# A change to a kernel

A Trainium2 kernel in raw Bass. Each change is traced through the code before it is run; then its result is given, and at the end why.

## The inputs

From the reference program:

~~~python
D_MODEL = 1024
BATCH = 1
SEQ = 256
DEPTH = 1
N_META = 16
LEAD = 128
N_PAD = LEAD - N_META
M_HEADS = 4
M_HEAD_DIM = D_MODEL // M_HEADS
M_INNER = M_HEADS * M_HEAD_DIM
CONV_W = 4
CHUNK = 64
F_BIAS_LO = 3.0
F_BIAS_HI = 6.0
A_HEADS = 8
A_HEAD_DIM = D_MODEL // (2 * A_HEADS)
A_VDIM = 2 * A_HEAD_DIM
A_INNER = A_HEADS * A_VDIM
Q_BLOCK = 128
N_EXPERTS = 16
N_GROUPS = 4
EXPERTS_PER_GROUP = N_EXPERTS // N_GROUPS
TOP_K = 2
D_EXPERT = D_MODEL
DN_ALPHA = (2 * DEPTH) ** 0.25
DN_BETA = (8 * DEPTH) ** -0.25
LN_EPS = 1e-5
NEG = -1e30
SPLITS = (M_INNER, M_INNER, M_HEADS, M_HEADS, A_INNER, A_INNER, A_INNER, D_MODEL, D_MODEL)
D_IN = 7176
kernel_name = 'hybrid_mlstm_diffattn_groupmoe_block'
~~~

The reference program's inputs, by name, type and shape:

~~~text
x: float32 [1, 256, 1024]
meta_tokens: float32 [16, 1024]
ln_in_g: float32 [1024]
ln_in_b: float32 [1024]
w_in: float32 [1, 1024, 7176]
conv_w: float32 [1, 4, 1024]
conv_b: float32 [1, 1024]
wq_m: float32 [1, 4, 256, 256]
wk_m: float32 [1, 4, 256, 256]
wv_m: float32 [1, 4, 256, 256]
b_i: float32 [1, 4]
b_f: float32 [1, 4]
m_norm_g: float32 [1, 1024]
lam_q1: float32 [1, 64]
lam_k1: float32 [1, 64]
lam_q2: float32 [1, 64]
lam_k2: float32 [1, 64]
a_norm_g: float32 [1, 128]
w_branch_m: float32 [1, 1024, 1024]
w_branch_a: float32 [1, 1024, 1024]
w_out: float32 [1, 1024, 1024]
ln1_g: float32 [1, 1024]
ln1_b: float32 [1, 1024]
ln2_g: float32 [1, 1024]
ln2_b: float32 [1, 1024]
w_router: float32 [1024, 16]
router_bias: float32 [16]
w_gate_e: float32 [1, 16, 1024, 1024]
w_up_e: float32 [1, 16, 1024, 1024]
w_down_e: float32 [1, 16, 1024, 1024]
~~~

## The kernel

This version passes the check below. Parts that the changes do not touch are left out, as marked.

~~~python
import math
from contextlib import ExitStack
import concourse.bass as bass
from concourse import mybir
F32 = mybir.dt.float32
F32R = mybir.dt.float32r
I32 = mybir.dt.int32
BF16 = mybir.dt.bfloat16
ALU = mybir.AluOpType
ACT = mybir.ActivationFunctionType
AX = mybir.AxisListType
P = 128
D = 1024
KB = D // P
META = 16
T = 256
S = META + T
# ... lines 18 to 20 left out
AH, AD, AV = 8, 64, 128
# ... lines 22 to 32 left out
XM, OG, KA, QA, VA, GA, GB, WM, WA = range(9)
COLUMN = {XM: 0, OG: 1024, QA: 2056, KA: 3080, VA: 4104, GA: 5128, GB: 6152}
MATRICES = [XM, OG, "heads", KA, QA, VA, GA, GB, WM, WA, "out"]
PIECES = 2 * KB
NBUF = 4
# ... lines 38 to 56 left out
def build(ctx, nc, x, meta, ln_in_g, ln_in_b, w_in, conv_w, conv_b, wq, wk, wv, b_i, b_f, m_norm_g,
# ... lines 58 to 90 left out
    minus_half = perm("minus_half", [P, 2 * AH])
# ... lines 92 to 94 left out
    chan = perm("chan", [P, 81])
# ... lines 96 to 117 left out
    rinv = perm("rinv", [P, 2, TT, 2])
    ssq, vea, rstda = (nc.alloc_sbuf_tensor_at(n, [P, TT * AH], F32, offset=stats8_at + 64 * i)
                       for i, n in enumerate(("ssq", "vea", "rstda")))
    AHEAD = 144 + S
    ahead_w = nc.alloc_sbuf_tensor_at("ahead_w", [P, AHEAD], BF16, offset=mrow_at)
# ... lines 123 to 130 stand in the diff
    rows_in = at("rows_in", [P, 2, D], F + 12288)
    HB = 4
    hfull = at("hfull", [P, HB, S], F + 55616)
    nmr0 = at("nmr0", [P, 1], F + 59968)
    lamv = at("lamv", [P, 4, AD], F + 23168)
    lamp = at("lamp", [P, 2, AD], F + 24192)
# ... lines 137 to 139 left out
    qm = at("qm", [P, KB, T], F)
# ... lines 141 to 147 left out
    before = at("before", [P, P], F + 39072)
# ... lines 149 to 154 left out
    wgt = at("wgt", [P, 2, 3, T], F + 29248)
# ... lines 156 to 159 left out
    qa = at("qa", [P, KB, T], F + 12288)
    sg = at("sg", [P, KB, T], F + 20480)
    vat = at("vat", [P, KB, S], F + 28672)
    oall = at("oall", [P, TT, D], F + 28672)
    att2 = at("att2", [P, P], F + 37376)
    ka = at("ka", [P, KB, S], F + 38720)
# ... lines 166 to 175 stand in the diff
    mg_hi = at("mg_hi", [P, KB, T], 0, F32R)
    mg_lo = at("mg_lo", [P, KB, T], 8192, F32R)
    h1 = at("h1", [P, TT, D], 17408)
    down_y = (at("down_y0", [P, 2, D], F + 8192), at("down_y1", [P, 2, D], F + 24576))
    ht = at("ht", [P, KB, T], F)
# ... lines 181 to 184 left out
    logit_parts = at("logit_parts", [P, T], F + 2048)
# ... lines 186 to 218 left out
    ps = nc.alloc_psum_tensor("ps", [P, 8, 512], F32)
    turned1 = ps[:, 0:4, :].rearrange("p a (b c) -> p (a b) c", c=T)
# ... lines 221 to 245 left out
    s.h_odd = nc.alloc_semaphore("h_odd")
    s.x1_ready = nc.alloc_semaphore("x1_ready")
    s.h_hi = nc.alloc_semaphore("h_hi")
    s.h_lo = nc.alloc_semaphore("h_lo")
    s.wif_split = nc.alloc_semaphore("wif_split")
    s.if_done = nc.alloc_semaphore("if_done")
# ... lines 252 to 257 stand in the diff
    s.hp_done = nc.alloc_semaphore("hp_done")
    s.hp_act = nc.alloc_semaphore("hp_act")
    s.conv_first = nc.alloc_semaphore("conv_first")
    s.gates_ready = nc.alloc_semaphore("gates_ready")
# ... lines 262 to 289 left out
    s.o_copied = nc.alloc_semaphore("o_copied")
# ... lines 291 to 293 left out
    s.ya_ready = nc.alloc_semaphore("ya_ready")
    s.ym_t = nc.alloc_semaphore("ym_t")
    s.ym_hi_s = nc.alloc_semaphore("ym_hi_s")
    s.ym_lo_s = nc.alloc_semaphore("ym_lo_s")
# ... lines 298 to 305 stand in the diff
    s.resid_done = nc.alloc_semaphore("resid_done")
    s.var1 = nc.alloc_semaphore("var1")
    s.rstd1 = nc.alloc_semaphore("rstd1")
    s.h1_ready = nc.alloc_semaphore("h1_ready")
# ... lines 310 to 345 left out
    evac = [nc.alloc_semaphore(f"evac_{n}") for n in range(9)]
# ... lines 347 to 352 left out
    META_ROWS = slice(32, 32 + META)
# ... lines 354 to 369 left out
    def piece(section, blk, kh):
        a = slot_of(section)
        return raw[:, a, 4 * kh:4 * kh + 4, bass.ds(blk * P, P)]
    def half_row(section, n):
        half, k = divmod(n, KB)
        if section == "out" and half:
            quarter, pair = divmod(k, 4)
            c0 = 512 + 256 * quarter
            return raw[:, slot_of(section), 2 * pair:2 * pair + 2, c0:c0 + 256]
        return raw[:, slot_of(section), k, 512 * half:512 * half + 512]
    def ring_row(buf, section, n):
        if section == "out" and n >= KB:
            return buf[:, n % NBUF, :].rearrange("p (a c) -> p a c", c=256)
        return buf[:, n % NBUF, :]
    OUT_PART = ((0, 512), (512, 256), (768, 256))
    def out_bank(part, t):
        return ps[:, 4 + 2 * t + part % 2, 0:OUT_PART[part][1]]
    FIRST_PIECE = {OG: PIECES * OG, "out": OUT_BASE}
# ... lines 388 to 393 stand in the diff
    @block.sync
    def _(sp):
        dram = {WM: w_bm[0], WA: w_ba[0], "out": w_out[0]}
        free = {KA: ("lo", 1), QA: ("lo", 2), VA: ("heads", 0), GA: ("lo", 3), GB: ("lo", 4),
                WM: ("lo", 5), WA: ("lo", 6), "out": ("lo", 7)}
        for j in range(3):
            src = meta if j == 0 else x[0, P * (j - 1):P * j, :]
            sp.dma_start(xt[0:src.shape[0], j, :], src).then_inc((s.x_in0, s.x_in1, s.x_in2)[j], 16)
        sp.wait_ge(s.x_in1, 16)
        for m, what in enumerate(MATRICES):
# ... lines 404 to 418 left out
            if what == "heads":
# ... lines 420 to 422 left out
                continue
            if what in free:
                kind, done = free[what]
                if kind == "lo":
                    sp.wait_ge(s.lo_ready, PIECES * done)
                else:
                    sp.wait_ge(s.hp_done, HEAD_GROUPS)
            for q in range(4):
                if what == XM:
# ... lines 432 to 434 left out
                    continue
                if what in dram:
                    src = rows_of(dram[what], q)
                else:
                    src = rows_of(w_in[0, :, COLUMN[what]:COLUMN[what] + D], q)
                sp.dma_start(raw_quarter(m % 3, q), src).then_inc(raw_in[m % 3][q], 16)
        sp.dma_start(flat(down_x[:]), flat(four_rows(w_down[0, 1], 0))).then_inc(down_x_in, 16)
        for j, (w, done) in enumerate(((w_gate, 8), (w_up, 9), (w_down, 10))):
# ... lines 443 to 448 left out
            sp.wait_ge(s.lo_ready, PIECES * done)
# ... lines 450 to 452 left out
            if j == 0:
                sp.wait_ge(evac[WM], KB + 2)
                sp.dma_start(flat(up_x_right[1][:]), flat(four_rows(w_up[0, 1], 1)[:, 2:4, :])).then_inc(up_x_in[2], 16)
                sp.dma_start(flat(down_y[0][:]), flat(four_rows(w_down[0, 1], 1)[:, 0:2, :])).then_inc(down_y_in[0], 16)
        sp.wait_ge(s.pieces_used, OUT_BASE + PIECES + NBUF)
# ... lines 458 to 541 left out
    def _(pool):
# ... lines 543 to 579 left out
        pool.sem_inc(s.xc_ready, 2)
# ... lines 581 to 598 left out
        pool.tensor_copy(ahead_w[:, META:META + P], ahead_b[:]).then_inc(s.masks_ready, 1)
# ... lines 600 to 617 left out
    def _(act):
# ... lines 619 to 624 left out
        for narrow, wide in ((ident_b, ident), (late_b, late), (ahead_b, ahead), (before_b, before)):
            act.copy(narrow[:], wide[:]).then_inc(s.masks_ready, 1)
        act.wait_ge(s.nmr_ready, 1)
        act.activation(xt[:, 1, :], xt[:, 1, :], ACT.Identity, bias=nmr0[:], scale=rstd[:, 1:2]).then_inc(s.x1_ready, 1)
        def split(section, blk, odd):
            for kh in range(2):
                if section == XM:
                    act.wait_ge(raw_in[0][blk // 2], 16)
                elif isinstance(blk, int) and blk == 0:
                    for q in (2 * kh, 2 * kh + 1):
                        act.wait_ge(raw_in[slot_of(section)][q], 16 * lap_of(section))
                act.wait_ge(s.pieces_used, blk * 2 + (PIECES * section + kh + 1))
# ... lines 637 to 659 stand in the diff
                    split(section, blk + 1, (blk + 1) % 2)
                    evacuate(section, blk, blk % 2)
                    if extra:
                        extra(blk, blk % 2)
            else:
                with act.Fori(0, KB // 2 - 1) as i:
                    for j in range(2):
                        split(section, i * 2 + (j + 1), (j + 1) % 2)
                        evacuate(section, i * 2 + j, j)
                        if extra:
                            extra(i * 2 + j, j)
            split(section, KB - 1, 1)
            evacuate(section, KB - 2, 0)
            if extra:
                extra(KB - 2, 0)
            if following in (OG, "out"):
                split_half_row(following, 0)
                split_half_row(following, 1)
            elif following is not None:
                split(following, 0, 0)
            evacuate(section, KB - 1, 1)
            if extra:
                extra(KB - 1, 1)
        def split_half_row(section, n):
            if n < KB and n % 2 == 0:
                act.wait_ge(raw_in[slot_of(section)][n // 2], 16 * lap_of(section))
            act.wait_ge(s.pieces_used, FIRST_PIECE[section] + n + 1)
            act.copy(ring_row(whi, section, n), half_row(section, n)).then_inc(s.hi_ready, 1)
        def conv_first(blk, odd):
            act.wait_ge(evac[XM], blk + 3)
            act.activation(xc[:, blk, :], xm[:, blk, 0:S], ACT.Identity, bias=chan[:, C_CONVB + blk:C_CONVB + blk + 1],
                           scale=c_conv(0, blk)).then_inc(s.conv_first, 1)
        def conv_sigmoid(behind, odd):
# ... lines 693 to 697 left out
            act.activation(csig[:, odd, :], xc[:, bass.ds(blk, 1), :], ACT.Sigmoid).then_inc(s.conv_sig, 1)
        split(XM, 0, 0)
        def full_half(k):
# ... lines 701 to 703 left out
            act.activation(hfull[:, k % HB, :], ps[:, 4 + k % 4, 0:S], ACT.Identity, bias=chan[:, C_LNB + k:C_LNB + k + 1],
                           scale=chan[:, C_LNG + k:C_LNG + k + 1]).then_inc(s.h_odd, 1)
        def high_half(k):
            act.wait_ge(s.h_odd if k % 2 else s.h_even, k // 2 + 1)
            act.copy(hi_h[:, k, :], hfull[:, k % HB, :]).then_inc(s.h_hi, 1)
# ... lines 709 to 715 left out
        def output_gate(half):
            act.wait_ge(s.pieces_used, PIECES * OG + KB * (half + 1) + NBUF)
            for t in range(TT):
                act.activation(ot[:, t, 512 * half:512 * half + 512], ps[:, OG_BANK[half][t], :], ACT.Sigmoid
                               ).then_inc(evac[OG], 1)
        act.wait_ge(s.hres_ready, TT)
        for blk in range(KB):
# ... lines 723 to 725 left out
            if blk == 0:
                act.wait_ge(s.gates_in, 48)
                act.copy(wif_parts[:, :, 0:MH], wif[:, :, MH:2 * MH]).then_inc(s.wif_split, 1)
                act.copy(wif_parts[:, :, 32:32 + MH], wif[:, :, 0:MH]).then_inc(s.wif_split, 1)
# ... lines 730 to 738 left out
        for g in range(16):
# ... lines 740 to 744 left out
            if g % 2 == 0:
                act.copy(qm[:, g // 2, :], ps[:, 4 + g % 4, 0:T]).then_inc(s.hp_act, 1)
            else:
                act.mul(km[:, g // 2, :], ps[:, 4 + g % 4, 0:S], MD ** -0.5).then_inc(s.hp_act, 1)
            if g == 3:
                act.wait_ge(s.scan_e, 1)
                act.activation(scan[:, 1, SCAN:], gtmp[:, 1, :], ACT.Exp, scale=-1.0).then_inc(s.act, 1)
# ... lines 752 to 758 left out
        for v in range(8):
# ... lines 760 to 767 left out
            act.copy(vm[:, st, h, 0:MD], ps[:, 4 + v % 4, 0:MD]).then_inc(s.hp_act, 1)
# ... lines 769 to 779 left out
        def keep_values(g):
# ... lines 781 to 784 left out
            act.copy(va[rows, st, 512 * half:512 * half + 512], ps[0:n, VA_BANK[g], :]).then_inc(s.va_ready, 1)
# ... lines 786 to 789 left out
        stream(VA, GA, left_values)
        def softmax_exp(h):
# ... lines 792 to 795 left out
            for t, (c0, n) in ((1, (144, S)), (0, (0, 144))):
                for half in range(2):
                    last = act.activation(ea[:, h % 2, half, c0:c0 + n], ps[:, 4 + 2 * (h % 2) + half, c0:c0 + n],
# ... lines 799 to 801 left out
        def squares(h):
            act.wait_ge(s.o_copied, h + 1)
            for t in range(TT):
                if h + t:
                    act.wait_ge(s.o_squared, TT * h + t)
                act.activation(junk[:], oall[:, t, P * h:P * h + P], ACT.Square,
                               accum_out=ssq[:, t * AH + h:t * AH + h + 1]).then_inc(s.o_squared, 1)
# ... lines 809 to 812 left out
        split(GA, 1, 1)
        softmax_exp(1)
        for h in range(AH):
# ... lines 816 to 818 left out
            act.copy(att[:], ps[:, 0, 0:3 * P]).then_inc(s.at_act, 1)
            if h + 2 < KB:
                split(GA, h + 2, h % 2)
            elif h + 2 == KB:
                split(GB, 0, 0)
            evacuate(GA, h, h % 2)
            if h + 2 < AH:
                softmax_exp(h + 2)
# ... lines 827 to 844 stand in the diff
                act.wait_ge(s.merged_s, blk + 3)
                act.copy(mg_hi[:, blk, :], merged[:, blk, :]).then_inc(s.mg_hi_s, 1)
        stream(WA, "out", merged_hi)
        merged_hi(KB, 0)
        for n in range(2, PIECES):
            split_half_row("out", n)
        act.activation(table_load[:], neglam[0:1, :], ACT.Exp)
        for b in range(4):
            act.wait_ge(s.ht_t1, b + 1)
            act.copy(ht[:, 2 * b:2 * b + 2, :], turned1[:, 2 * b:2 * b + 2, :]).then_inc(s.ht_ready, 1)
        act.wait_ge(s.ht_t1, 5)
        act.copy(logit_parts[:], ps[:, 0, 0:T]).then_inc(s.ht_ready, 1)
# ... lines 857 to 861 left out
        for t in range(TT):
            act.activation(h1[:, t, :], h1[:, t, :], ACT.Identity, bias=nmr[:, t:t + 1],
                           scale=rstd[:, t:t + 1]).then_inc(s.h1_ready, 1)
        act.wait_ge(s.gath_done, 1)
        act.copy(xsb[:], ps[:, B_GATH, :]).then_inc(s.xsb_ready, 1)
        act.wait_ge(s.units_ready, 1)
        count = act.value_load(total[:], min_val=NE, max_val=UNITS - 2)
        with act.Fori(0, count) as u:
            act.wait_ge(s.gate_used, u * 4 + 4)
            act.activation(hs[:], ps[:, B_GATE, :], ACT.Sigmoid).then_inc(s.gsig_ready, 1)
            act.wait_ge(s.gath_done, u + 2)
            act.copy(xsb[:], ps[:, B_GATH, :]).then_inc(s.xsb_ready, 1)
            act.wait_ge(s.ht_done, u + 1)
            act.copy(hid[:], ps[:, B_HT, :].rearrange("p (a c s) -> p a c s", c=2, s=SLOTS)).then_inc(s.hid_ready, 1)
            act.wait_ge(s.down_used, u * 4 + 4)
            act.wait_ge(s.wpt_ready, u * 2 + 3)
            act.activation(z_hi[:], ps[:, B_Z, :], ACT.Identity, scale=slot_weight[:]).then_inc(s.z_ready, 1)
# ... lines 879 to 882 left out
        act.mul(tail_sums[:, 1:2], tail_sums[:, 0:1], -1.0 / D).then_inc(s.tail_sum, 1)
# ... lines 884 to 887 left out
    def _(dve):
# ... lines 889 to 899 left out
        def tile_norm(j):
            n = rows[j]
            dve.tensor_scalar(xt[0:n, j, :], xt[0:n, j, :], mv[0:n, j, 0:1], rstd[0:n, j:j + 1],
                              ALU.subtract, ALU.mult).then_inc(s.xn_ready, 1)
# ... lines 904 to 922 left out
        dve.tensor_copy(chan[:], ps[:, 3, 0:81]).then_inc(s.chan_ready, 1)
# ... lines 924 to 926 left out
        own(dve.tensor_scalar(chan[:, C_AG:C_AG + 1], chan[:, C_AG:C_AG + 1], 1.0 - LAM_INIT, None, ALU.mult))
        def full_half(k):
            dve.wait_ge(s.ht_t, k + 1)
            dve.tensor_scalar(hfull[:, k % HB, :], ps[:, 4 + k % 4, 0:S], chan[:, C_LNG + k:C_LNG + k + 1],
                              chan[:, C_LNB + k:C_LNB + k + 1], ALU.mult, ALU.add).then_inc(s.h_even, 1)
        def low_half(k):
            dve.wait_ge(s.h_hi, k + 1)
            dve.tensor_tensor(lo_h[:, k, :], hfull[:, k % HB, :], hi_h[:, k, :].bitcast(F32),
                              ALU.subtract).then_inc(s.h_lo, 1)
        def split(section, blk, odd):
            for kh in range(2):
                b = 2 * odd + kh
                dve.wait_ge(s.hi_ready, blk * 2 + (PIECES * section + kh + 1))
                dve.tensor_tensor(wlo[:, b, :].rearrange("p (k c) -> p k c", c=P), piece(section, blk, kh),
# ... lines 941 to 992 stand in the diff
            elif following is not None:
                split(following, 0, 0)
            close(KB - 1, 1)
        def split_half_row(section, n):
            dve.wait_ge(s.hi_ready, FIRST_PIECE[section] + n + 1)
            dve.tensor_tensor(ring_row(wlo, section, n), half_row(section, n), ring_row(whi, section, n).bitcast(F32),
                              ALU.subtract).then_inc(s.lo_ready, 1)
        def conv(last_blk, odd):
# ... lines 1001 to 1004 left out
            for w in range(1, CONV):
                for b, blk in enumerate(pair):
                    if w > 1:
                        dve.wait_ge(s.dve, own.n - 1 + (w == CONV - 1 and b == 1))
                    ins = dve.scalar_tensor_tensor(out=xc[:, bass.ds(blk, 1), :], in0=xm[:, bass.ds(blk, 1), w:w + S],
                                                   scalar=c_conv(w, blk), in1=xc[:, bass.ds(blk, 1), :],
# ... lines 1011 to 1039 left out
        dve.wait_ge(evac[XM], KB + 2)
        for blk in range(KB):
# ... lines 1042 to 1044 left out
            if blk == 0:
# ... lines 1046 to 1050 left out
                dve.sem_inc(s.wif_split, 1)
# ... lines 1052 to 1076 left out
        dve.tensor_copy(qm[:, 2, :], ps[:, 4, 0:T]).then_inc(s.hp_act, 1)
# ... lines 1078 to 1083 left out
        def prefix(src, dst, op):
            step = 1
            while step < S:
# ... lines 1087 to 1089 left out
                src, dst, step = dst, src, 2 * step
# ... lines 1091 to 1100 left out
        dve.scalar_tensor_tensor(out=gtmp[:, 1, :], in0=scan[:, b_at, SCAN:], scalar=-1.0, in1=mrow[:],
                                 op0=ALU.mult, op1=ALU.subtract).then_inc(s.gates_ready, 1)
# ... lines 1103 to 1115 left out
        dve.tensor_copy(at_col[META_ROWS, 2, :], ps[0:META, B_AUX, 8:12]).then_inc(s.aux_ready, 1)
# ... lines 1117 to 1146 left out
        dve.wait_ge(evac[OG], 2 * TT)
# ... lines 1148 to 1159 left out
        def head_norm(blk, odd):
            dve.wait_ge(s.rstd8_ready, 1)
            h1_ = hh8[:, bass.ds(blk, 1), :].rearrange("p a b -> p (a b)")
            dve.tensor_scalar(h1_, h1_, mv8[:, bass.ds(blk, 1), 0], rstd8[:, bass.ds(blk, 1)],
                              ALU.subtract, ALU.mult).then_inc(s.hn_ready, 1)
        stream(KA, QA, head_stats, per=1)
# ... lines 1166 to 1185 left out
        def row_max(h):
            dve.wait_ge(s.s_done, h + 1)
            b = 4 + 2 * (h % 2)
            for t, (c0, n) in enumerate(((0, 144), (144, S))):
                last = dve.tensor_reduce(nmax[:, h % 2, t, :], ps[:, b:b + 2, c0:c0 + n], AX.X, ALU.max, negate=True)
            last.then_inc(s.nmax_done, 1)
        def combine(h):
# ... lines 1193 to 1199 left out
            for t, (c0, n) in enumerate(((0, 144), (144, S))):
                ins = dve.scalar_tensor_tensor(out=ea[:, e, 0, c0:c0 + n], in0=ea[:, e, 1, c0:c0 + n],
                                               scalar=rinv[:, e, t, 1:2], in1=ea[:, e, 0, c0:c0 + n],
# ... lines 1203 to 1207 left out
        def take_output(h):
            dve.wait_ge(s.av_done, h + 1)
            for t in range(TT):
                ins = dve.tensor_scalar(oall[:, t, P * h:P * h + P], ps[:, t, 3 * P:4 * P],
                                        rinv[:, h % 2, t, 0:1], None, ALU.mult)
                if t:
                    ins.then_inc(s.o_copied, 1)
# ... lines 1215 to 1219 left out
        split(GA, 1, 1)
        for h in range(AH):
            dve.wait_ge(s.tr_done, h + 1)
            dve.tensor_copy(att2[0:META, :], ps[0:META, 1, 0:P]).then_inc(s.at_dve, 1)
            dve.tensor_copy(att2[META_ROWS, :], ps[0:META, 1, P:2 * P]).then_inc(s.at_dve, 1)
            if h + 1 < AH:
                combine(h + 1)
            if h + 2 < AH:
                row_max(h + 2)
            if h + 2 < KB:
# ... lines 1230 to 1235 stand in the diff
            some = slice(n0, n0 + n)
# ... lines 1237 to 1258 stand in the diff
                dve.tensor_scalar(vea[:], ssq[:], 1.0 / AV, EPS, ALU.mult, ALU.add).then_inc(s.vara, 1)
                dve.wait_ge(s.o_copied, AH)
# ... lines 1261 to 1277 stand in the diff
        def residual_part(t, part):
            c0, n = OUT_PART[part]
            dve.scalar_tensor_tensor(out=h1[:, t, c0:c0 + n], in0=hres[:, t, c0:c0 + n], scalar=ALPHA, in1=out_bank(part, t),
                                     op0=ALU.mult, op1=ALU.add).then_inc(s.resid_done, 1)
        def stats_part(t, part):
            c0, n = OUT_PART[part]
            dve.wait_ge(s.resid_done, TT * part + t + 1)
            for q in range(c0 // 256, (c0 + n) // 256):
                own(dve.bn_stats(stats8[:, 4 * t + q, :], h1[:, t, 256 * q:256 * q + 256]))
        dve.wait_ge(s.hres_ready, TT)
        for n in range(2, PIECES):
            split_half_row("out", n)
            if n == KB + NBUF - 1:
                dve.wait_ge(s.pieces_used, OUT_BASE + KB + NBUF)
                residual_part(0, 0)
            elif n == KB + NBUF:
                residual_part(1, 0)
            elif n in (KB + NBUF + 1, KB + NBUF + 2):
                stats_part(n - (KB + NBUF + 1), 0)
        for part, used in ((1, 12), (2, PIECES)):
            dve.wait_ge(s.pieces_used, OUT_BASE + used + NBUF)
# ... lines 1299 to 1319 left out
        def load_unit(u):
            return (dve.value_load(unit_of[0:1, 0, bass.ds(u, 1)], min_val=0, max_val=NE - 1),
                    dve.value_load(unit_of[0:1, 1, bass.ds(u, 1)], min_val=0, max_val=MAXBLK - 1))
        def pick_tokens(e, b):
            for t in range(TT):
                dve.tensor_scalar(pick[:, t, :], slotno[:].rearrange("p a b -> p (a b)"), boff[:, bass.ds(b, 1)],
                                  slot[:, t, bass.ds(e, 1)], ALU.add, ALU.is_equal).then_inc(s.pick_ready, 1)
# ... lines 1327 to 1409 left out
        src = 0
        for step in (1, 2, 4, 8):
# ... lines 1412 to 1414 left out
            src = 1 - src
# ... lines 1416 to 1420 left out
        dve.tensor_copy(blocks[:, 1, :], ends_f[:, 1 - src, 32:]).then_inc(s.units_ready, 1)
# ... lines 1422 to 1451 left out
        e1, b1 = load_unit(1)
# ... lines 1453 to 1463 left out
        with dve.Fori(0, count) as u:
# ... lines 1465 to 1482 left out
            dve.scalar_tensor_tensor(out=z_lo[:], in0=ps[:, B_Z, :], scalar=slot_weight[:], in1=z_hi[:].bitcast(F32),
                                     op0=ALU.mult, op1=ALU.subtract).then_inc(s.acc_base, 1)
        variance(0)
        dve.wait_ge(s.rows_in_in, 64)
        for t in range(TT):
            if t:
                dve.wait_ge(s.tail_sum, 2)
            for c in range(2):
                cols = slice(512 * c, 512 * c + 512)
                own(dve.scalar_tensor_tensor(out=raw[:, ESLOT[0], t, cols], in0=tail_x[:, cols] if t else ps[:, B_ACC[c], :],
                                             scalar=tail_sums[:, 1:2] if t else mv[:, t, 0:1], in1=rows1[:, 0, cols],
                                             op0=ALU.add if t else ALU.subtract, op1=ALU.mult))
# ... lines 1495 to 1501 left out
    def _(pe):
        mm = pe.matmul
        pe.sem_inc(s.pieces_used, NBUF)
        def keep_warm(bank_no, n):
            for _ in range(n):
                mm(ps[:, bank_no, 0:P], ident[:], ident[:], start=True, stop=True)
        def warm_up(n):
            for _ in range(n):
                mm(ps[:, 2, 0:S], mparts[:, 0:P], mparts[:], start=True, stop=True)
# ... lines 1511 to 1518 left out
        for k in range(KB):
# ... lines 1520 to 1522 left out
            c = slice(P * k, P * k + P)
            b = 4 + k % 4
            pe.transpose(ps[:, b, 0:META], xt[0:META, 0, c], ident[0:META, 0:META])
            pe.transpose(ps[:, b, META:META + P], xt[:, 1, c], ident[:])
# ... lines 1527 to 1538 stand in the diff
            last.then_inc(s.pieces_used, 1)
        def stream(section, hi, lo, c0, before_sem, blocks=KB, start=0):
            n = width(section, c0)
            if before_sem is not None:
                pe.wait_ge(*before_sem)
            if start == 0:
# ... lines 1545 to 1551 stand in the diff
                        products(o, 2 * j + kh, hi, lo, c0, n, kh)
        def stream_piece(section, hi, lo, c0, blk, kh, by_k=False):
            n = width(section, c0)
# ... lines 1555 to 1561 stand in the diff
                stream_piece(XM, hi_h, lo_h, 0, blk, kh, blk == 0)
        stream(XM, hi_h, lo_h, 0, None, KB, 2)
        for n in range(PIECES):
            half, k = divmod(n, KB)
            if n == KB:
                pe.wait_ge(evac[XM], KB + 2)
            pe.wait_ge(s.lo_ready, PIECES * OG + n + 1)
            for t in range(TT):
                o = ps[:, OG_BANK[half][t], :]
                c = slice(META + P * t, META + P * t + P)
                mm(o, hi_h[:, k, c], whi[:, n % NBUF, :], start=(k == 0), stop=False)
                mm(o, lo_h[:, k, c], whi[:, n % NBUF, :], start=False, stop=False)
                last = mm(o, hi_h[:, k, c], wlo[:, n % NBUF, :], start=False, stop=(k == KB - 1))
            last.then_inc(s.pieces_used, 1)
        pe.wait_ge(s.wif_split, 3)
        pe.wait_ge(evac[OG], 1)
        for k in range(KB):
            mm(ps[:, 2, 0:S], wif_parts[:, k, :], hi_h[:, k, :], start=(k == 0), stop=False)
            last = mm(ps[:, 2, 0:S], wif_parts[:, k, :], lo_h[:, k, :], start=False, stop=(k == KB - 1))
# ... lines 1581 to 1583 left out
        def gate_columns():
# ... lines 1585 to 1587 left out
            for t in range(TT):
                last = pe.transpose(ps[:, B_AUX, 12 + MH * t:12 + MH * t + MH], gtmp[:, 1, META + P * t:META + P * t + P],
                                    ident[0:MH, 0:MH])
            last.then_inc(s.gates_t, 1)
        for g in range(16):
# ... lines 1593 to 1597 left out
            for c in range(2):
                w = hw[:, 8 * (g % 2) + 2 * h + c, P * eb:P * eb + P]
                c0 = META if g % 2 == 0 else 0
                last = mm(ps[:, 4 + g % 4, 0:S - c0], w, xc[:, 2 * h + c, c0:S], start=(c == 0), stop=(c == 1))
            last.then_inc(s.hp_done, 1)
        pe.wait_ge(evac[OG], 2 * TT)
# ... lines 1604 to 1619 left out
        def scores(h):
# ... lines 1621 to 1629 left out
            for st, (c0, t0, rows, m0, mn) in enumerate(((0, 0, P, META, 112), (256, 112, P, 0, P),
                                                         (400, 240, META, 0, META))):
                to = META_ROWS if st == 2 else slice(0, P)
                mm(ps[to, b, c0:c0 + T - t0], part_sel[0:64 + MH, h:h + 1].to_broadcast([64 + MH, rows]),
                   mparts[0:64 + MH, META + t0:S], start=True, stop=False, skip_group_check=True)
                last = mm(ps[to, b, c0:c0 + mn], ident_b[0:rows, 0:rows], late_b[0:rows, m0:m0 + mn], start=False,
                          stop=True, skip_group_check=True)
# ... lines 1637 to 1642 left out
            for st, (c0, t0, rows) in enumerate(((0, 0, P), (256, 112, P), (400, 240, META))):
                to = META_ROWS if st == 2 else slice(0, P)
                for c in range(2):
                    last = mm(ps[to, b, c0:c0 + T - t0], km[:, 2 * h + c, STILES[st][0]:STILES[st][0] + rows],
                              qm[:, 2 * h + c, t0:T], start=(c == 0), stop=(c == 1))
            last.then_inc(s.sc_done, 1)
        def numerators(h):
            pe.wait_ge(s.w_done, h + 1)
            if h == 0:
                pe.wait_ge(evac[OG], 2 * TT)
# ... lines 1653 to 1656 left out
            few = slice(0, META)
            for t, st, rows, opens, closes in ((0, 0, slice(0, P), True, False), (1, 0, slice(0, P), True, False),
                                               (1, 1, slice(0, P), False, False), (0, 1, few, False, True),
                                               (1, 2, META_ROWS, False, True)):
                last = mm(ps[:, 2 * (h % 2) + t, 0:MD + 1], wgt[rows, h % 2, st, P * t:P * t + P],
                          vm[rows, st, h, :], start=opens, stop=closes)
            last.then_inc(s.num_done, 1)
        scores(0)
        for h in range(MH):
            if h + 1 < MH:
                scores(h + 1)
# ... lines 1668 to 1674 stand in the diff
        stream(VA, hi_h, lo_h, 0, (evac[KA], KB + 2), KB - 2)
        def turn_values(g):
            st, half = g % 3, g // 3
            s0, n = STILES[st]
# ... lines 1679 to 1681 left out
        def attend(h):
# ... lines 1683 to 1685 left out
            for half in range(2):
                mm(ps[:, b + half, 0:AHEAD], ident_b[:], ahead_w[:], start=True, stop=False, skip_group_check=True)
            for t, (c0, n) in enumerate(((0, 144), (144, S))):
                for half in range(2):
                    r = slice(AD * half, AD * half + AD)
                    last = mm(ps[:, b + half, c0:c0 + n], qa[r, h, P * t:P * t + P], ka[r, h, 0:n], start=False,
                              stop=True, skip_group_check=True)
            last.then_inc(s.s_done, 1)
        for kh in range(2):
            stream_piece(VA, hi_h, lo_h, 0, KB - 2, kh)
        pe.wait_ge(evac[VA], 4 + 2)
        for g in range(3):
            turn_values(g)
        for kh in range(2):
            stream_piece(VA, hi_h, lo_h, 0, KB - 1, kh)
        pe.wait_ge(evac[QA], KB + 2)
# ... lines 1702 to 1704 left out
        attend(0)
        attend(1)
        pe.wait_ge(evac[VA], KB + 2)
        for g in range(3, 6):
# ... lines 1709 to 1715 stand in the diff
                for t in range(TT):
                    c = T * (k % 2) + P * t
                    last = pe.transpose(ps[:, 4 + k // 2, c:c + P], src[:, t, P * k:P * k + P], ident[:])
            last.then_inc(turned, 1)
        for h in range(AH):
            e = h % 2
            pe.wait_ge(s.attn_done, h + 1)
            if h >= 1:
                pe.wait_ge(s.at_act, h)
                pe.wait_ge(s.at_dve, 2 * h)
                pe.wait_ge(s.o_copied, h)
            pe.transpose(ps[:, 0, 0:P], ea[:, e, 0, 0:P], ident[:])
            pe.transpose(ps[:, 0, P:2 * P], ea[:, e, 0, 144:144 + P], ident[:])
            pe.transpose(ps[:, 0, 2 * P:3 * P], ea[:, e, 0, 144 + P:144 + 2 * P], ident[:])
            pe.transpose(ps[0:META, 1, 0:P], ea[:, e, 0, P:P + META], ident[:])
            pe.transpose(ps[0:META, 1, P:2 * P], ea[:, e, 0, 144 + 2 * P:144 + S], ident[:]).then_inc(s.tr_done, 1)
# ... lines 1732 to 1738 stand in the diff
                turn(hh, s.ym_t, range(4))
            pe.wait_ge(s.at_act, h + 1)
            pe.wait_ge(s.at_dve, 2 * h + 2)
            c = slice(P * h, P * h + P)
            o1, o2 = ps[:, 0, 3 * P:4 * P], ps[:, 1, 3 * P:4 * P]
            mm(o1, att[:, 0:P], va[:, 0, c], start=True, stop=False, skip_group_check=True)
            mm(o2, att[:, P:2 * P], va[:, 0, c], start=True, stop=False, skip_group_check=True)
            mm(o2, att[:, 2 * P:3 * P], va[:, 1, c], start=False, stop=False, skip_group_check=True)
            mm(o1, att2[0:META, :], va[0:META, 1, c], start=False, stop=True, skip_group_check=True)
# ... lines 1748 to 1764 stand in the diff
                pe.wait_ge(s.resid_done, TT * part + t + 1)
                for k in range(c0 // P, (c0 + n) // P):
                    last = pe.transpose(turned1[:, k, P * t:P * t + P], h1[:, t, P * k:P * k + P], ident[:])
                    if t == TT - 1 and k % 2:
                        last.then_inc(s.ht_t1, 1)
        def logits(half):
            pe.wait_ge(s.ht_ready, 2 * half + 2)
            for g in range(4):
                k = 4 * half + g
                both = k - g // 3
                last = mm(ps[32 * g:32 * g + 32, 0, 0:T], wr[:, both:both + 2, :].rearrange("p a e -> p (a e)"), ht[:, k, :],
                          start=(half == 0), stop=(half == 1))
            return last
        for n in range(PIECES):
# ... lines 1779 to 1788 left out
            for i, k in enumerate(ks):
                w1, w2 = (w[:, n % NBUF, width_n * i:width_n * i + width_n] for w in (whi, wlo))
                for t in range(TT):
                    o = out_bank(part, t)
                    c = slice(P * t, P * t + P)
                    mm(o, mg_hi[:, k, c], w1, start=(k == 0), stop=False)
                    mm(o, mg_lo[:, k, c], w1, start=False, stop=False)
                    last = mm(o, mg_hi[:, k, c], w2, start=False, stop=(k == KB - 1))
            last.then_inc(s.pieces_used, 1)
            if n == PIECES - 2:
                pe.wait_ge(evac[WM], KB + 2)
                pe.wait_ge(evac[WA], KB + 2)
                turn_part(0)
        def clear(bank_no, alone):
            mm(ps[:, bank_no, :].rearrange("p (r c) -> p r c", c=P), zero_b[:].to_broadcast([P, P]),
               before_b[:].unsqueeze(1).to_broadcast([P, 4, P]), start=True, stop=alone, skip_group_check=True)
# ... lines 1805 to 1831 left out
        mm(ps[:, 0, 2 * NE:3 * NE], ones_b, mask_b[:, 1, :], start=False, stop=True, **g).then_inc(s.rank_done, 1)
        def scatter(z_no, last=False):
# ... lines 1834 to 1851 left out
        def turn_rows(bank_no, rows, turned):
            for a in range(4):
                last = pe.transpose(ps[:, bank_no, P * a:P * a + P], every_fourth(rows, a), ident[:])
            last.then_inc(turned, 1)
# ... lines 1856 to 1917 left out
        def expert(e, odd, loaded=None):
# ... lines 1919 to 1954 left out
~~~

## The check

Each version is built for the chip and then run in the instruction-level simulator with its race detector on. The run must end, and the outputs must be finite and agree with the reference within bounds. A version can fail by a data race, a semaphore race, a deadlock, NaN or inf, wrong values, a read of memory that it has not written, or a refusal by the build. The simulator fills memory that was never written with NaN and refuses most reads of bytes that still belong to an earlier tile.

## Change 1, to the kernel above

~~~diff
--- before.py
+++ after.py
@@ -123,8 +123,8 @@
     work = (top[0] + 63) // 64 * 64
     def at(name, shape, offset, dt=F32):
         return nc.alloc_sbuf_tensor_at(name, shape, dt, offset=work + offset)
-    hi_h = at("hi_h", [P, KB, S], 0, F32R)
-    lo_h = at("lo_h", [P, KB, S], 8704, F32R)
+    h_parts = at("h_parts", [P, 2, KB, S], 0, F32R)
+    hi_h, lo_h = h_parts[:, 0], h_parts[:, 1]
     hres = at("hres", [P, TT, D], 17408)
     F = 25600
     xt = at("xt", [P, 3, D], F)
@@ -166,10 +166,10 @@
     ea = at("ea", [P, 2, 2, 416], F + 47424)
     att = at("att", [P, 3 * P], F + 54080)
     junk = at("junk", [P, P], F + 36864)
-    ym_hi = at("ym_hi", [P, KB, T], F, F32R)
-    ym_lo = at("ym_lo", [P, KB, T], F + 8192, F32R)
-    ya_hi = at("ya_hi", [P, KB, T], F + 36864, F32R)
-    ya_lo = at("ya_lo", [P, KB, T], F + 45056, F32R)
+    ym_parts = at("ym_parts", [P, 2, KB, T], F, F32R)
+    ya_parts = at("ya_parts", [P, 2, KB, T], F + 36864, F32R)
+    ym_hi, ym_lo = ym_parts[:, 0], ym_parts[:, 1]
+    ya_hi, ya_lo = ya_parts[:, 0], ya_parts[:, 1]
     sg2 = at("sg2", [P, KB, T], F + 55616)
     merged = at("merged", [P, KB, T], F + 28672)
     mtmp = at("mtmp", [P, 2, T], F + 53248)
@@ -252,6 +252,9 @@
     s.hi_ready = nc.alloc_semaphore("hi_ready")
     s.lo_ready = nc.alloc_semaphore("lo_ready")
     s.pieces_used = nc.alloc_semaphore("pieces_used")
+    s.half_out = nc.alloc_semaphore("half_out")
+    s.halves_added = nc.alloc_semaphore("halves_added")
+    s.sg2_ready = nc.alloc_semaphore("sg2_ready")
     s.conv_acc = nc.alloc_semaphore("conv_acc")
     s.conv_sig = nc.alloc_semaphore("conv_sig")
     s.xc_ready = nc.alloc_semaphore("xc_ready")
@@ -298,8 +301,6 @@
     s.ya_t = nc.alloc_semaphore("ya_t")
     s.ya_hi_s = nc.alloc_semaphore("ya_hi_s")
     s.ya_lo_s = nc.alloc_semaphore("ya_lo_s")
-    s.ym_full = nc.alloc_semaphore("ym_full")
-    s.ya_full = nc.alloc_semaphore("ya_full")
     s.merged_s = nc.alloc_semaphore("merged_s")
     s.mg_hi_s = nc.alloc_semaphore("mg_hi_s")
     s.mg_lo_s = nc.alloc_semaphore("mg_lo_s")
@@ -388,6 +389,7 @@
     OG_BANK = ((2, 3), (0, 1))
     def bank(section, blk_odd):
         return 2 * (section % 2) + blk_odd
+    HALVED = (QA, GA, GB, WM, WA)
     def c_conv(w, blk):
         return chan[:, bass.ds(w * KB + blk, 1)]
     C_CONVB, C_LNG, C_LNB, C_MG, C_AG, C_L1G, C_L1B = 32, 40, 48, 56, 64, 65, 73
@@ -637,23 +639,26 @@
                 b = 2 * odd + kh
                 act.copy(whi[:, b, :].rearrange("p (k c) -> p k c", c=P), piece(section, blk, kh)).then_inc(s.hi_ready, 1)
         def evacuate(section, blk, odd):
-            if section in (WM, WA):
-                return
             act.wait_ge(s.pieces_used, blk * 2 + (PIECES * section + 2 + NBUF))
             src = ps[:, bank(section, odd), :]
             b1 = bass.ds(blk, 1)
+            if section in (WM, WA):
+                if section == WA:
+                    act.wait_ge(s.merged_s, blk + 1)
+                act.copy(mtmp[:, odd:odd + 1, :], src[:, 0:T].unsqueeze(1)).then_inc(s.half_out, 1)
+                return
             if section == XM:
                 act.copy(xm[:, b1, CONV - 1:], src[:, 0:S].unsqueeze(1)).then_inc(evac[XM], 1)
             elif section == KA:
                 act.copy(ka[:, b1, :], src[:, 0:S].unsqueeze(1)).then_inc(evac[KA], 1)
             elif section == QA:
-                act.mul(qa[:, b1, :], src[:, 0:T].unsqueeze(1), AD ** -0.5).then_inc(evac[QA], 1)
+                act.mul(qa[:, b1, :], src[:, 0:T].unsqueeze(1), AD ** -0.5).then_inc(s.half_out, 1)
             elif section == VA:
                 act.copy(vat[:, b1, :], src[:, 0:S].unsqueeze(1)).then_inc(evac[VA], 1)
             elif section == GA:
-                act.copy(sg[:, b1, :], src[:, 0:T].unsqueeze(1)).then_inc(evac[GA], 1)
+                act.copy(sg[:, b1, :], src[:, 0:T].unsqueeze(1)).then_inc(s.half_out, 1)
             else:
-                act.activation(sg2[:, b1, :], src[:, 0:T].unsqueeze(1), ACT.Sigmoid).then_inc(evac[GB], 1)
+                act.copy(sg2[:, b1, :], src[:, 0:T].unsqueeze(1)).then_inc(s.half_out, 1)
         def stream(section, following, extra=None):
             if section in (XM, GB, WA):
                 for blk in range(KB - 2):
@@ -827,18 +832,24 @@
             if h:
                 squares(h - 1)
         squares(AH - 1)
-        def branch_hi(full, hi_sem, hi):
-            def step(blk, odd):
-                act.wait_ge(full, blk + 1)
-                act.copy(hi[:, bass.ds(blk, 1), :], mtmp[:, odd:odd + 1, :]).then_inc(hi_sem, 1)
-            return step
-        ym_step = branch_hi(s.ym_full, s.ym_hi_s, ym_hi)
+        turned = ps[:, 4:8, :].rearrange("p a (b c) -> p (a b) c", c=T)
+        def ym_step(blk, odd):
+            act.wait_ge(s.ym_t, 2)
+            act.wait_ge(s.ym_lo_s, blk + 1)
+            act.mul(ym_hi[:, blk:blk + 1, :], turned[:, blk:blk + 1, :], chan[:, C_MG + blk:C_MG + blk + 1]).then_inc(s.ym_hi_s, 1)
+        def ya_and_gate(blk, odd):
+            act.wait_ge(s.ya_t, 1)
+            act.wait_ge(s.ya_lo_s, blk + 1)
+            b1 = bass.ds(blk, 1)
+            act.mul(ya_hi[:, b1, :], turned[:, b1, :], chan[:, C_AG:C_AG + 1]).then_inc(s.ya_hi_s, 1)
+            act.wait_ge(evac[GB], blk + 3)
+            act.activation(sg2[:, b1, :], sg2[:, b1, :], ACT.Sigmoid).then_inc(s.sg2_ready, 1)
         def gate_and_hi(blk, odd):
             ym_step(blk, odd)
             act.wait_ge(evac[GA], blk + 3)
             act.activation(sg[:, blk, :], sg[:, blk, :], ACT.Sigmoid).then_inc(s.sg_ready, 1)
         stream(GB, WM, gate_and_hi)
-        stream(WM, WA, branch_hi(s.ya_full, s.ya_hi_s, ya_hi))
+        stream(WM, WA, ya_and_gate)
         def merged_hi(ahead, odd):
             blk = ahead - 1
             if blk >= 0:
@@ -941,52 +952,52 @@
                                   whi[:, b, :].bitcast(F32).rearrange("p (k c) -> p k c", c=P),
                                   ALU.subtract).then_inc(s.lo_ready, 1)
         def evacuate(section, blk, odd):
-            if section not in (WM, WA):
+            if section not in HALVED:
                 return
-            dve.wait_ge(s.pieces_used, blk * 2 + (PIECES * section + 2 + NBUF))
-            src = ps[:, bank(section, odd), 0:T].unsqueeze(1)
+            dve.wait_ge(s.half_out, blk + (KB * HALVED.index(section) + 1))
+            src = ps[:, bank(section, odd), T:2 * T].unsqueeze(1)
             b1 = bass.ds(blk, 1)
-            if section == WM:
+            half = mtmp[:, odd:odd + 1, :]
+            if section == QA:
+                dve.scalar_tensor_tensor(out=qa[:, b1, :], in0=src, scalar=AD ** -0.5, in1=qa[:, b1, :], op0=ALU.mult,
+                                         op1=ALU.add).then_inc(evac[QA], 1)
+            elif section == GA:
+                dve.tensor_tensor(sg[:, b1, :], src, sg[:, b1, :], ALU.add).then_inc(evac[GA], 1)
+            elif section == GB:
+                dve.tensor_tensor(sg2[:, b1, :], src, sg2[:, b1, :], ALU.add).then_inc(evac[GB], 1)
+            elif section == WM:
+                dve.tensor_tensor(half, src, half, ALU.add).then_inc(s.halves_added, 1)
                 dve.wait_ge(s.sg_ready, blk + 1)
-                dve.tensor_tensor(merged[:, b1, :], src, sg[:, b1, :], ALU.mult).then_inc(evac[WM], 1)
+                dve.wait_ge(s.halves_added, blk + 1)
+                dve.tensor_tensor(merged[:, b1, :], half, sg[:, b1, :], ALU.mult).then_inc(evac[WM], 1)
             else:
-                dve.wait_ge(s.merged_s, blk + 1)
-                dve.tensor_tensor(mtmp[:, odd:odd + 1, :], src, sg2[:, b1, :], ALU.mult).then_inc(evac[WA], 1)
+                dve.tensor_tensor(half, src, half, ALU.add).then_inc(evac[WA], 1)
+                dve.wait_ge(s.sg2_ready, blk + 1)
                 dve.wait_ge(evac[WA], blk + 3)
-                dve.tensor_tensor(merged[:, b1, :], mtmp[:, odd:odd + 1, :], merged[:, b1, :],
-                                  ALU.add).then_inc(s.merged_s, 1)
-        def stream(section, following, extra=None, per=0, ahead_of=None):
+                dve.tensor_tensor(half, half, sg2[:, b1, :], ALU.mult).then_inc(s.halves_added, 1)
+                dve.wait_ge(s.halves_added, blk + (KB + 1))
+                dve.tensor_tensor(merged[:, b1, :], half, merged[:, b1, :], ALU.add).then_inc(s.merged_s, 1)
+        def stream(section, following, extra=None, per=0):
             n0 = own.n
             def close(blk, odd):
-                if section == WA:
-                    evacuate(section, blk, odd)
+                evacuate(section, blk, odd)
                 if extra:
                     extra(blk, odd)
-                if section != WA:
-                    evacuate(section, blk, odd)
             if section in (XM, GB, WA):
                 for blk in range(KB - 2):
-                    if ahead_of:
-                        ahead_of(blk, blk % 2)
                     split(section, blk + 1, (blk + 1) % 2)
                     close(blk, blk % 2)
             else:
                 with dve.Fori(0, KB // 2 - 1) as i:
                     own.base = i * (2 * per)
                     for j in range(2):
-                        if ahead_of:
-                            ahead_of(i * 2 + j, j)
                         split(section, i * 2 + (j + 1), (j + 1) % 2)
                         close(i * 2 + j, j)
                 assert own.n == n0 + 2 * per
                 own.base = 0
                 own.n = n0 + (KB - 2) * per
-            if ahead_of:
-                ahead_of(KB - 2, 0)
             split(section, KB - 1, 1)
             close(KB - 2, 0)
-            if ahead_of:
-                ahead_of(KB - 1, 1)
             if following in (OG, "out"):
                 split_half_row(following, 0)
                 split_half_row(following, 1)
@@ -1230,6 +1241,7 @@
                 split(GA, h + 2, h % 2)
             elif h + 2 == KB:
                 split(GB, 0, 0)
+            evacuate(GA, h, h % 2)
             take_output(h)
         o4 = oall[:].rearrange("p t (h v) -> p (t h) v", v=AV)
         def output_norm(n0, n):
@@ -1237,22 +1249,16 @@
             dve.wait_ge(s.rstda_ready, 1)
             dve.tensor_tensor(o4[:, some, :], o4[:, some, :], rstda[:, some].unsqueeze(2).to_broadcast([P, n, AV]),
                               ALU.mult).then_inc(s.ya_ready, 1)
-        def branch(full, hi_sem, lo_sem, hi, lo, gain):
-            def scale(blk, odd):
-                dve.wait_ge(lo_sem, blk + 1)
-                dve.tensor_scalar(mtmp[:, odd:odd + 1, :], turned[:, bass.ds(blk, 1), :], gain(blk), None,
-                                  ALU.mult).then_inc(full, 1)
+        turned = ps[:, 4:8, :].rearrange("p a (b c) -> p (a b) c", c=T)
+        def branch(hi_sem, lo_sem, hi, lo, gain):
             def low(blk, odd):
                 dve.wait_ge(hi_sem, blk + 1)
                 b1 = bass.ds(blk, 1)
-                dve.tensor_tensor(lo[:, b1, :], mtmp[:, odd:odd + 1, :], hi[:, b1, :].bitcast(F32),
-                                  ALU.subtract).then_inc(lo_sem, 1)
-            dve.sem_inc(lo_sem, 2)
-            return scale, low
-        turned = ps[:, 4:8, :].rearrange("p a (b c) -> p (a b) c", c=T)
-        dve.wait_ge(s.ym_t, 2)
-        scale, low = branch(s.ym_full, s.ym_hi_s, s.ym_lo_s, ym_hi, ym_lo,
-                            lambda blk: chan[:, bass.ds(blk + C_MG, 1)])
+                dve.scalar_tensor_tensor(out=lo[:, b1, :], in0=turned[:, b1, :], scalar=gain(blk), in1=hi[:, b1, :].bitcast(F32),
+                                         op0=ALU.mult, op1=ALU.subtract).then_inc(lo_sem, 1)
+            dve.sem_inc(lo_sem, 1)
+            return low
+        low = branch(s.ym_hi_s, s.ym_lo_s, ym_hi, ym_lo, lambda blk: chan[:, bass.ds(blk + C_MG, 1)])
         def norm_and_low(blk, odd):
             if blk == 0:
                 dve.wait_ge(s.o_squared, TT * AH)
@@ -1261,17 +1267,15 @@
             else:
                 output_norm(0 if blk == 1 else 2 * blk, 4 if blk == 1 else 2)
             low(blk, odd)
-        stream(GB, WM, norm_and_low, ahead_of=scale)
-        dve.wait_ge(s.ya_t, 1)
-        scale, low = branch(s.ya_full, s.ya_hi_s, s.ya_lo_s, ya_hi, ya_lo, lambda blk: chan[:, C_AG:C_AG + 1])
-        stream(WM, WA, low, ahead_of=scale)
+        stream(GB, WM, norm_and_low)
+        stream(WM, WA, branch(s.ya_hi_s, s.ya_lo_s, ya_hi, ya_lo, lambda blk: chan[:, C_AG:C_AG + 1]))
         def merged_lo(ahead, odd):
             blk = ahead - 1
             if blk >= 0:
                 dve.wait_ge(s.mg_hi_s, blk + 1)
                 dve.tensor_tensor(mg_lo[:, blk, :], merged[:, blk, :], mg_hi[:, blk, :].bitcast(F32),
                                   ALU.subtract).then_inc(s.mg_lo_s, 1)
-        dve.wait_ge(s.ya_lo_s, KB + 2)
+        dve.wait_ge(evac[WM], KB + 2)
         dve.sem_inc(s.merged_s, 2)
         stream(WA, "out", merged_lo)
         merged_lo(KB, 0)
@@ -1527,12 +1531,23 @@
             pe.transpose(ps[:, b, META + P:S], xt[:, 2, c], ident[:]).then_inc(s.ht_t, 1)
         def width(section, c0):
             return S - c0 if section not in (WM, WA) else T
+        def out_of(section, blk_odd, n):
+            return ps[:, bank(section, blk_odd), 0:2 * T if n == T else n]
         def products(o, b, hi, lo, c0, n, kh, by_k=False):
             for kk in range(4):
                 k = 4 * kh + kk
                 if by_k:
                     pe.wait_ge(s.h_lo, k + 1)
                 w1, w2 = whi[:, b, P * kk:P * kk + P], wlo[:, b, P * kk:P * kk + P]
+                if n == T:
+                    both, high = hi[:, :, k, c0:c0 + n], hi[:, 0, k, c0:c0 + n]
+                    if k == KB - 1:
+                        mm(o[:, 0:T], w2, high, start=False, stop=False, skip_group_check=True)
+                    last = mm(o.rearrange("p (a c) -> p a c", c=T), w1, both, start=(k == 0), stop=(k == KB - 1),
+                              skip_group_check=True)
+                    if k < KB - 1:
+                        mm(o[:, 0:T], w2, high, start=False, stop=False, skip_group_check=True)
+                    continue
                 mm(o, w1, hi[:, k, c0:c0 + n], start=(k == 0), stop=False)
                 mm(o, w1, lo[:, k, c0:c0 + n], start=False, stop=False)
                 last = mm(o, w2, hi[:, k, c0:c0 + n], start=False, stop=(k == KB - 1))
@@ -1545,7 +1560,7 @@
                 pe.sem_inc(evac[section], 2)
             with pe.Fori(start // 2, blocks // 2) as i:
                 for j in range(2):
-                    o = ps[:, bank(section, j), 0:n]
+                    o = out_of(section, j, n)
                     pe.wait_ge(evac[section], i * 2 + (j + 1))
                     for kh in range(2):
                         pe.wait_ge(s.lo_ready, i * 4 + (PIECES * section + 2 * j + kh + 1))
@@ -1555,7 +1570,7 @@
             if kh == 0:
                 pe.wait_ge(evac[section], blk + 1)
             pe.wait_ge(s.lo_ready, PIECES * section + 2 * blk + kh + 1)
-            products(ps[:, bank(section, blk % 2), 0:n], 2 * (blk % 2) + kh, hi, lo, c0, n, kh, by_k)
+            products(out_of(section, blk % 2, n), 2 * (blk % 2) + kh, hi, lo, c0, n, kh, by_k)
         pe.sem_inc(evac[XM], 2)
         for blk in range(2):
             for kh in range(2):
@@ -1668,7 +1683,7 @@
             numerators(h)
         stream(KA, hi_h, lo_h, 0, (s.hh_done, TT * (MH - 1)))
         pe.wait_ge(s.hh_done, TT * MH)
-        stream(QA, hi_h, lo_h, META, None)
+        stream(QA, h_parts, None, META, None)
         pe.wait_ge(s.rout_in, 1)
         mm(ps[:, 7, 0:2 * NE], one[:].to_broadcast([P, P]), rout_sum[:].rearrange("p a e -> p (a e)"), start=True,
            stop=True).then_inc(s.rout_done, 1)
@@ -1709,7 +1724,7 @@
             turn_values(g)
         pe.sem_inc(evac[GA], 2)
         for kh in range(2):
-            stream_piece(GA, hi_h, lo_h, META, 0, kh)
+            stream_piece(GA, h_parts, None, META, 0, kh)
         pe.wait_ge(s.va_ready, 6)
         def turn(src, turned, ks=range(KB)):
             for k in ks:
@@ -1732,7 +1747,7 @@
             if h + 2 < AH:
                 attend(h + 2)
             if h + 1 < KB:
-                stream_piece(GA, hi_h, lo_h, META, h + 1, 0)
+                stream_piece(GA, h_parts, None, META, h + 1, 0)
             else:
                 pe.wait_ge(s.exp_done, 2 * AH)
                 pe.wait_ge(s.hn_ready, TT * MH)
@@ -1748,17 +1763,16 @@
             mm(o2, att2[META_ROWS, :], va[META_ROWS, 2, c], start=False, stop=True,
                skip_group_check=True).then_inc(s.av_done, 1)
             if h + 1 < KB:
-                stream_piece(GA, hi_h, lo_h, META, h + 1, 1)
+                stream_piece(GA, h_parts, None, META, h + 1, 1)
             else:
                 turn(hh, s.ym_t, range(4, KB))
-        stream(GB, hi_h, lo_h, META, (s.o_copied, AH))
-        pe.wait_ge(s.ym_full, KB)
+        stream(GB, h_parts, None, META, (s.o_copied, AH))
+        pe.wait_ge(s.ym_lo_s, KB + 1)
         pe.wait_ge(s.ya_ready, KB - 1)
         turn(oall, s.ya_t)
-        pe.wait_ge(s.ym_lo_s, KB + 2)
-        stream(WM, ym_hi, ym_lo, 0, (evac[GA], KB + 2))
-        pe.wait_ge(s.ya_lo_s, KB + 2)
-        stream(WA, ya_hi, ya_lo, 0, (evac[GB], KB + 2))
+        stream(WM, ym_parts, None, 0, (evac[GA], KB + 2))
+        pe.wait_ge(s.ya_lo_s, KB + 1)
+        stream(WA, ya_parts, None, 0, (evac[GB], KB + 2))
         def turn_part(part):
             c0, n = OUT_PART[part]
             for t in range(TT):
~~~

### Trace

1. The hunks.
- `hi_h`/`lo_h` become views of `h_parts` [P,2,8,272]; `ym_*`, `ya_*` become views of `ym_parts`, `ya_parts`.
- New semaphores `half_out`, `halves_added`, `sg2_ready`; `ym_full`, `ya_full` removed.
- `HALVED = (QA, GA, GB, WM, WA)`.
- ACT `evacuate`: columns 0:T of the bank go to `qa`, `sg`, `sg2` or `mtmp`, incrementing `half_out`.
- ACT `ym_step`, `ya_and_gate` read `turned` (banks 4 to 7) directly; the `sg2` sigmoid moves into the WM stream.
- DVE `evacuate` adds columns T:2T; `close` always evacuates first; `ahead_of` goes; `evacuate(GA, ...)` joins the head loop.
- DVE `branch` keeps only `low`, seed 1; the wait before the `merged_s` seed becomes `evac[WM] >= KB+2`.
- PE `products` writes 512 columns when n == T; waits on `ym_lo_s`, `ya_lo_s` become KB+1.

2. Layout. 8·272·4 = 8704 and 8·256·4 = 8192 bytes, the old offsets of the low parts, so the bytes are unchanged. Width: QA, GA, GB have 272−16 = 256 = T; WM, WA have T. All five are passed a parts tensor. XM, KA, VA have n = 272 and keep the old path.

3. Matmul flags. Output is [P,2,256] fp32, exactly one bank; `both` streams 512 elements. At k = 0 the `w1` matmul has `start=True` over the whole bank, then `w2` adds onto 0:T. The Trainium skill, "PSUM — Partial Sum Buffer", states that a matmul without `first_mm` adds where the bit is set; the first matmul set all 512 columns. Left half = w1·hi + w2·hi, right half = w1·lo; the sum equals the old three products.

4. Is `pieces_used` incremented too early? For kh = 0 (k = 3) `last` is the `w1` matmul, and `mm(o[:, 0:T], w2, high, ...)` comes after it. `last.then_inc(s.pieces_used, 1)` therefore fires on completion of an instruction that precedes the final read of `wlo[:, b, 384:512]`. For kh = 1 (k = 7) the `w2` matmul is placed before `last`, so that piece is covered.

5. Who next writes that `wlo` slot? Take QA (section 3), block 0, kh = 0: slot b = 0, piece 48; its increment brings `pieces_used` to 4+49 = 53. Block 2, kh = 0 reuses slot 0. ACT `split` waits `pieces_used >= blk*2 + (PIECES*section + kh + 1)` = 4+48+1 = 53, copies into `whi[:, 0]` and increments `hi_ready`. DVE `split` waits only `hi_ready >= 53` and writes `wlo[:, 0, :]`, all 512 columns. So that chain orders the DVE write after the `w1` matmul at k = 3 but not after the trailing `w2` matmul.

6. Does program order on ACT or DVE supply a later count? ACT runs split(1), evacuate(0), split(2), evacuate(1). `evacuate(QA, 0)` waits `pieces_used >= 0 + 48 + 2 + 4` = 54, the increment of block 0, kh = 1, whose `last` follows the trailing matmul. The Trainium skill, "TensorE: Matmul & The Clock Gate", states that matmuls start and end in program order. So split(2) on ACT is behind 54, and step 5's gap closes inside `stream`. In general split(blk+2) follows evacuate(blk) in the loop. The tail: split(7), evacuate(6), split(following,0), evacuate(7): split(7) follows evacuate(5); the following section's block 0 (slots 0, 1) follows evacuate(6). Then the next stream's first line, split(following,1), follows evacuate(7). For WA, `split_half_row("out", 0)` follows evacuate(6); n = 2 follows evacuate(7). All closed.

7. The GA head loop has a different order. ACT per head h: `act.copy(att...)`, `split(GA, h + 2, h % 2)`, then `evacuate(GA, h, h % 2)`. Here split(h+2) comes before evacuate(h). It reuses the slot of block h, kh = 0. On PE, block 0 (both pieces) is issued before the loop; block h+1 is issued in trip h, kh = 0 after the `tr_done` transposes, kh = 1 after `av_done`. So both pieces of block h precede the transposes of head h. DVE opens trip h with `dve.wait_ge(s.tr_done, h + 1)` before its own `split(GA, h + 2, ...)`; that increment rides a PE transpose issued after the trailing matmul of block h. Closed for h = 0 to 5, and for h = 6, where `split(GB,0,0)` replaces block 6's slots. GB block 1 follows evacuate(GA,7).

8. Bank hand-off. `half_out` counts 8 per section in order QA, GA, GB, WM, WA; DVE waits blk + 8·index + 1, so it reads a bank only after ACT has finished with it, and PE reuse waits `evac`, now incremented by DVE. GA uses banks 2, 3 (5 % 2 = 1), away from attention banks 0, 1. WM uses 2, 3, WA 0, 1. In WM the bank is read by the first add; `evac[WM]` comes after the `halves_added` wait. The lines calling `stream(QA, ...)` on DVE are left out.

9. `mtmp`. WM block blk: ACT overwrites `mtmp[odd]`, last read by the multiply of blk−2 that increments `evac[WM]` to blk+1. ACT waits `pieces_used` for block blk, which PE produced after `evac[WM] >= blk+1`. WA: ACT waits `merged_s >= blk+1`; blocks 0, 1 need the seed, given after `evac[WM] >= 10`; block 2 needs 3, the final add of block 0. DVE chain in WA: `evac[WA] >= blk+3`, then `halves_added >= blk+9` (8 from WM). Counts agree; block 7 needs 16.

10. `turned`. ACT block blk waits `ym_lo_s >= blk+1`: seed 1, so block 1 waits for low(0); DVE low(blk) waits `ym_hi_s >= blk+1`. The two engines alternate strictly and never share a bank. PE overwrites banks 4 to 7 after `ym_lo_s >= 9`. The `ya` pair is the same. The low part is turned·gain − hi, as before.

11. Seeds. The `ya_lo_s` seed is a DVE `sem_inc` before WM's stream; could low(0)'s increment meet ACT's wait for 1 instead? low(0) needs `ya_hi_s >= 1`, which needs that wait. `evac[GB] >= blk+3`, `sg2_ready`, `evac[GA] >= blk+3` match one increment per block over seed 2.

12. Removed waits. The QA add writes `qa` after ACT's multiply, through `half_out`; `attend` waits `evac[QA] >= 10`. `ya_parts` at F+36864 overlaps `junk` and `att2`; ACT writes it after `ya_t`, behind the `squares` results through `ya_ready`. Deadlock in the head loop: DVE evacuate(GA,h) needs ACT's evacuate(h), which needs ACT split(h+2) and block h on PE, already issued; PE's block h+1 needs `evac[GA] >= h+2`, from DVE trip h−1. No cycle.

13. Weighing. No fault follows from the printed lines. The riskiest new access is the trailing `w2` matmul at k = 3, uncovered by its own `pieces_used` increment; it is closed by the `evacuate` wait on `blk * 2 + (PIECES * section + 2 + NBUF)` in the streams and by `dve.wait_ge(s.tr_done, h + 1)` in the head loop. The forecast is a pass, with a data race on `wlo` as the residual risk.

Verdict before the run: it passes the check (chance of passing: 66 in 100).

### Result

The version passed the check. It also gave the right result on a Trainium2 chip.

## Why change 1 passed

A near version failed with a data race:

~~~text
PsumBankConflict: PSUM bank conflict (core 0): Activation READ(ps) and the earlier DVE READ(ps) both use PSUM bank 4, partitions 0-31, and nothing orders them: the earlier instruction is DVE instruction #375 and engine Activation is only synchronized with DVE instructions through #372.
[cut]
~~~

From that version to this one:

~~~diff
--- before.py
+++ after.py
@@ -836,7 +836,9 @@
         def ym_step(blk, odd):
             act.wait_ge(s.ym_t, 2)
+            act.wait_ge(s.ym_lo_s, blk + 1)
             act.mul(ym_hi[:, blk:blk + 1, :], turned[:, blk:blk + 1, :], chan[:, C_MG + blk:C_MG + blk + 1]).then_inc(s.ym_hi_s, 1)
         def ya_and_gate(blk, odd):
             act.wait_ge(s.ya_t, 1)
+            act.wait_ge(s.ya_lo_s, blk + 1)
             b1 = bass.ds(blk, 1)
             act.mul(ya_hi[:, b1, :], turned[:, b1, :], chan[:, C_AG:C_AG + 1]).then_inc(s.ya_hi_s, 1)
@@ -1255,4 +1257,5 @@
                 dve.scalar_tensor_tensor(out=lo[:, b1, :], in0=turned[:, b1, :], scalar=gain(blk), in1=hi[:, b1, :].bitcast(F32),
                                          op0=ALU.mult, op1=ALU.subtract).then_inc(lo_sem, 1)
+            dve.sem_inc(lo_sem, 1)
             return low
         low = branch(s.ym_hi_s, s.ym_lo_s, ym_hi, ym_lo, lambda blk: chan[:, bass.ds(blk + C_MG, 1)])
@@ -1765,9 +1768,9 @@
                 turn(hh, s.ym_t, range(4, KB))
         stream(GB, h_parts, None, META, (s.o_copied, AH))
-        pe.wait_ge(s.ym_lo_s, KB)
+        pe.wait_ge(s.ym_lo_s, KB + 1)
         pe.wait_ge(s.ya_ready, KB - 1)
         turn(oall, s.ya_t)
         stream(WM, ym_parts, None, 0, (evac[GA], KB + 2))
-        pe.wait_ge(s.ya_lo_s, KB)
+        pe.wait_ge(s.ya_lo_s, KB + 1)
         stream(WA, ya_parts, None, 0, (evac[GB], KB + 2))
         def turn_part(part):
~~~

The exposed place is `turned`, banks 4 to 7, which ACT (`act.mul(ym_hi...)`) and DVE (`low`) now both read. Each bank holds two blocks of T = 256 columns, so blocks 0 and 1 share bank 4. The deciding rule is in the Trainium skill, "PSUM — Partial Sum Buffer": two engines on one bank × quadrant at once collide, read against read and disjoint columns included. The message agrees with it.

`dve.wait_ge(hi_sem, blk + 1)` orders DVE's block after ACT's. The reverse order comes from `act.wait_ge(s.ym_lo_s, blk + 1)` with the seed `dve.sem_inc(lo_sem, 1)`: ACT's block 1 needs 2, the seed plus `low` of block 0. The `ya` pair has the same wait on `ya_lo_s`.

The near version lacks these waits and the seed. Its message names an Activation read of bank 4 unordered against DVE instruction #375, likely ACT's block 1 against `low` of block 0. The seed also moves PE's waits to `KB + 1` = 9. The near version on a chip: not run; by that page a real overlap raises an error and can corrupt the reads.

Before the change only DVE read `turned` and ACT copied from `mtmp`, so this pair is new.

The trace in hindsight. Step 10 decided it: the `ym_lo_s` wait with seed 1 makes ACT and DVE alternate, the order the near version lacks. Step 10's "never share a bank" holds only in time: blocks 0 and 1 both lie in bank 4, which is why the wait is needed. Step 11 errs in one detail: `sg2_ready` has no seed, and its wait for `blk + 1` counts one increment per block from zero, so its conclusion stands. Step 13 ranked the trailing `w2` matmul as riskiest, whereas the only failure on record is on `turned`; the pass settles the `wlo` doubt of steps 4 to 7 (counts 53, 54) for this run. Step 8 rested on the left-out DVE call for QA; step 12's "behind the `squares` results" rested partly on left-out lines around `vara` and `rstda_ready`."}

To carry over. When a change gives a PSUM region a second reading engine, map block indices to banks and check for a wait in both directions, since reads of different columns of one bank × quadrant still conflict. If a seed is added for that wait, recount every other wait on the same semaphore.
